# A change to a kernel

A Trainium2 kernel in raw Bass. Each change is traced through the code before it is run; then its result is given, and at the end why.

## The inputs

From the reference program:

~~~python
D_MODEL = 2048
BATCH = 1
SEQ = 256
DEPTH = 2
MIX_WIDTH = D_MODEL
A_HEAD_DIM = 64
A_WIDTH = 3 * D_MODEL // 8
A_Q_HEADS = A_WIDTH // A_HEAD_DIM
A_KV_HEADS = A_Q_HEADS // 3
A_GROUP = A_Q_HEADS // A_KV_HEADS
A_KV_WIDTH = A_KV_HEADS * A_HEAD_DIM
WINDOW = 128
ATTN_BLOCK = 128
ROPE_THETA = 500000.0
ROT_DIM = A_HEAD_DIM // 4
B_WIDTH = D_MODEL // 4
B_CONV_WIDTH = 31
C_HEAD_DIM = 128
C_HEADS = (MIX_WIDTH - A_WIDTH - B_WIDTH) // C_HEAD_DIM
C_WIDTH = C_HEADS * C_HEAD_DIM
C_CONV_WIDTH = 4
CHUNK = 64
EPS = 1e-6
MAX_POS_OFFSET = 4096
COL_SPLITS = (A_WIDTH, A_KV_WIDTH, A_KV_WIDTH, A_WIDTH,
              2 * B_WIDTH, B_WIDTH,
              3 * C_WIDTH, C_HEADS, C_HEADS, C_WIDTH)
IN_COLS = sum(COL_SPLITS)
EXPAND = 2
D_INNER = EXPAND * D_MODEL
PLE_DIM = 256
N_MIXERS = 2
POOL_WINDOWS = (2, 4, 8, 16)
N_POOL_GROUPS = len(POOL_WINDOWS)
POOL_GROUP_DIM = D_INNER // N_POOL_GROUPS
LRU_HEADS = 16
LRU_BLOCK = D_INNER // LRU_HEADS
CONV_WIDTH = 4
def setup_inputs(seed=0):
    out = dict(first_inputs(seed))
    for name, value in second_inputs(seed + 1).items():
        if name != "x":
            out[name + "_2"] = value
    return out
def setup_inputs(seed=0):
    import zlib
    import numpy as np
    out = dict(_drawn_inputs(seed))
    spreads = {}
    factors = {'norm_w': 2.894,
     'q_norm_w': 8.0,
     'k_norm_w': 8.0,
     'sinks': 18.051,
     'b_conv_b': 5.075,
     'b_ln_w': 8.0,
     'b_ln_b': 8.0,
     'b_pw_b': 6.482,
     'c_onorm_w': 5.056,
     'conv_b_2': 26.952,
     'lru_ba_2': 194.001,
     'lru_bx_2': 64.0,
     'g_ple_in_2': 32.84,
     'g_pre_2': 6.934,
     'g_post_2': 8.0,
     'pool_b_2': 8.0,
     'pool_scale_2': 8.0,
     'lru_wa_2': 4.732,
     'g_ple_out_2': 8.0}
    for name, (base, spread) in spreads.items():
        noise = np.random.default_rng([zlib.crc32(name.encode()), seed]).standard_normal(out[name].shape)
        drawn = base * np.exp(spread * noise) if base else spread * noise
        out[name] = __import__('jax').numpy.asarray(drawn.astype(out[name].dtype))
    for name, factor in factors.items():
        out[name] = (out[name] * factor).astype(out[name].dtype)
    return out
~~~

## The kernel

This version passes the check below. Parts that the changes do not touch are left out, as marked.

~~~python
import numpy as np
import concourse.bass as bass
from concourse import mybir
from contextlib import ExitStack
F32 = mybir.dt.float32
F32R = mybir.dt.float32r
I32 = mybir.dt.int32
ALU = mybir.AluOpType
ACT = mybir.ActivationFunctionType
AX = mybir.AxisListType
T = 256
NRAW = 5
# ... lines 13 to 123 left out
def table_order():
    first = ["eps", "norm_w", "ones", "ident", "invf", "b_conv_w", "b_conv_b", "c_conv_w", "c_a_log", "c_dt_bias"]
    return first + [n for n in list(const_columns()) + CHAN + ROW if n not in first]
def column_table():
    at, n = {}, 0
    const = const_columns()
    for name in table_order():
        at[name] = n
        n += const[name].shape[1] if name in const else int(np.prod(SHAPE[name])) // (128 if name in CHAN else 1)
    return at, n
class Signals:
# ... lines 135 to 137 left out
        self.at = {}
        self.bank = {}
# ... lines 140 to 146 left out
    def to(self, name, *key):
        return self.sem[name], self.at[name, key] if self.final else 1
# ... lines 149 to 159 left out
    def wait_ge(self, sem, value):
        if self.seen.get(id(sem), 0) < value:
            self.seen[id(sem)] = value
            self.e.wait_ge(sem, value)
def rest(n):
    for _ in range(n):
# ... lines 166 to 177 left out
    def begin(g, first=False):
# ... lines 179 to 181 left out
def program(nc, wall, tab, pos_d, pT_d, xin, xT_d, gpost_d, gplo_d, xsave, out):
# ... lines 183 to 188 left out
    with ctx:
# ... lines 190 to 215 left out
        PS = ctx.enter_context(nc.psum_tensor("PS", [128, 4096], F32))
        K = Signals(nc, ctx)
        up, to = K.up, K.to
# ... lines 219 to 245 left out
        def sbank(*key):
            i = K.bank.get(key, 0)
            return PS[:, 2048 + 512 * i:2560 + 512 * i]
        ident, ones = tbl("ident"), tbl("ones")
# ... lines 250 to 259 left out
        KB, EG, DS, DI, KD = (sc(o0 + 1536 * k, 1536) for k in range(5))
        SS, VN = CK[:, 0:768], KB[:, 0:768]
        UU, TT_, XX = sc(0, 1536), sc(1536, 1536), sc(3072, 1536)
        TC, UC, XC = TT_[:, 0:768], TT_[:, 768:1536], XX[:, 0:768]
        RV, RW, U2, WT, OC = KB, CV, TT_, XX, DS
# ... lines 265 to 276 left out
        UCS = (Q[:, 15372:16396], Q[:, 20512:21536])
# ... lines 278 to 291 left out
        def six(ap):
            return ap[:, 0:384].rearrange("p (u c) -> p u c", u=6)
# ... lines 294 to 296 left out
        for c, ch in enumerate(chunks):
            count[ch[0], ch[1]] = c
        za_end = {}
        for c, (name, l, k0, nk, c0, n) in enumerate(chunks):
# ... lines 301 to 303 left out
        lru_end = max(c for c, ch in enumerate(chunks) if ch[0] == "w_in_2" and ch[1] == 1)
        pool_end = max(c for c, ch in enumerate(chunks) if ch[0] == "w_in_2" and ch[1] == 0)
# ... lines 306 to 309 left out
        for c, (name, l, k0, nk, c0, n) in enumerate(chunks):
# ... lines 311 to 313 left out
        def sync(e, w):
# ... lines 315 to 317 left out
            for c, (name, l, k0, nk, c0, n) in enumerate(chunks):
                if c == 12:
                    e.dma_start(TB[:, NM:], tab[:, NM:]).then_inc(*up("tab", by=16))
                if c == 8:
                    e.dma_start(TB[:, NH:NM], tab[:, NH:NM]).then_inc(*up("near", by=16))
# ... lines 323 to 338 left out
        def tensor(e, w):
# ... lines 340 to 342 left out
            def mm(o, l, r, start=True, stop=True):
                return e.matmul(o, l, r, start=start, stop=stop, skip_group_check=True)
# ... lines 345 to 364 left out
            class Group:
                def __init__(self, src, ready, ncols, mode, nk):
# ... lines 367 to 369 left out
                    self.bank = [bank(self.g, b) for b in range(4 if mode == "wide" else 2)]
                def feed(self, kts=None, col=0, half=None):
                    c = here["c"]
                    name, l, k0, nk, c0, n = chunks[c]
                    if c in split_no:
                        s = split_no[c] % NSPL
                        hi, lo = (v[:, i, 0:nk * n].rearrange("p (k n) -> p k n", k=nk)
                                  for v, i in ((WH, s), (WL, c % NRAW)))
                        w.wait_ge(*to("lo", c))
# ... lines 379 to 384 left out
                    for kl, kt in enumerate(kts):
# ... lines 386 to 390 left out
                        elif self.mode == "wide":
                            passes = ((lo, x[:, 0]), (hi, x.rearrange("p k t -> p (k t)")))
                        else:
                            passes = ((lo, x[:, 0]), (hi, x[:, 1]), (hi, x[:, 0]))
                        for n_p, (wt, s) in enumerate(passes):
                            first = self.done == 0 and n_p == 0
                            last = self.done == self.nk - 1 and n_p == len(passes) - 1
                            end = kl == nk - 1 and n_p == len(passes) - 1
                            if self.mode == "wide":
                                for j in range(4):
                                    i = mm(self.bank[j][:, 512 - s.shape[1]:512], wt[:, kl, 128 * j:128 * j + 128], s,
                                           start=first, stop=last)
                            elif self.mode == "cm":
                                for j in range(self.ncols // 128):
                                    i = mm(self.bank[j // 2][:, 256 * (j % 2):256 * (j % 2) + 256],
                                           wt[:, kl, col + 128 * j:col + 128 * j + 128], s,
                                           start=first and j % 2 == 0, stop=last)
                            else:
                                for j in range(2):
                                    i = mm(self.bank[j][:, 0:self.ncols], s[:, 128 * j:128 * j + 128],
                                           wt[:, kl, col:col + self.ncols], start=first, stop=last)
# ... lines 412 to 416 left out
                        for _ in range(4 * (kl + 1) // nk - 4 * kl // nk):
# ... lines 418 to 420 left out
                def halves(self, l):
                    c = here["c"]
                    name, _, k0, nk, c0, n = chunks[c]
                    hi, lo = (v[:, i, 0:nk * n].rearrange("p (k n) -> p k n", k=nk)
                              for v, i in ((WH, split_no[c] % NSPL), (WL, c % NRAW)))
                    w.wait_ge(*to("lo", c))
                    for j in range(2):
                        for kl in range(nk):
                            x = self.src(k0 + kl)
                            for n_p, (wt, s) in enumerate(((lo, x[:, 0]), (hi, x[:, 1]), (hi, x[:, 0]))):
                                i = mm(self.bank[j][:, 0:n], s[:, 128 * j:128 * j + 128], wt[:, kl], start=False,
# ... lines 432 to 435 left out
                    for _ in range(4):
# ... lines 437 to 446 left out
            def turn(n, i, *ready):
                w.wait_ge(*to(*ready))
                for k in (4 * i, 4 * i + 2):
                    b = side(("norm", n, k), ("norm_a", n, "xt", k + 1) if n in (1, 2) and i < 3 else
                             ("norm_v", n, "hl", k + 1))
                    for j in range(2):
                        for t in range(2):
                            c = 128 * (k + j)
                            o = e.transpose(b[:, 256 * j + 128 * t:256 * j + 128 * t + 128], X[:, t, c:c + 128], ident)
                    o.then_inc(*up("norm_p", n, k))
            def first_opening():
                g = Group(from_h, lambda kt: [hl_of(0, kt)], 512, "cm", 16)
                b = side(("norm", 0, "rb"), ("norm_a", 0, "rb"))
                for i in range(8):
                    g.feed()
                    w.wait_ge(*to("norm_a", 0, "sq", i))
                    for k in (2 * i, 2 * i + 1):
                        o = mm(b[:, 0:256], ones, SQ0[:, k, :], start=(k == 0), stop=(k == 15))
                o.then_inc(*up("norm_p", 0, "rb"))
            def factors():
                w.wait_ge(*to("near"))
                w.wait_ge(*to("norm_a", 0, "rb"))
                b = side(("norm", 0, "sm"), ("norm_v", 0, "sm"))
                for t in range(2):
                    o = e.transpose(b[:, 128 * t:128 * t + 128], RBT[:, 128 * t:128 * t + 128], ident)
                o.then_inc(*up("norm_p", 0, "sm"))
            def opening(n, *steps, mode="cm"):
                def factors():
# ... lines 475 to 477 left out
                    mm(b[:, 0:256], ones, SM[:, 704:960]).then_inc(*up("norm_p", n, "rb"))
# ... lines 479 to 486 left out
            def decays(l):
# ... lines 488 to 490 left out
                mm(b[:, 0:12], tbl("cum"), gs[:, 12:24])
                mm(b[:, 16:28], ones, gs[:, 12:24], start=False).then_inc(*up("dn_p", l, "gc"))
                for k in range(3):
                    b = side(("dn", l, "eg", k), ("dn_v", l, "di", k), ("dn_a", l, "eg", k))
                    for j in range(4):
                        u = 4 * k + j
                        i = mm(b[:, 128 * j:128 * j + 128], gs[:, 12 + u:13 + u].to_broadcast([128, 128]),
                               tbl("cum"), start=(j == 0))
                    i.then_inc(*up("dn_p", l, "eg", k))
            def delta_net(l):
# ... lines 501 to 503 left out
                for k in range(6):
                    b = side(("dn", l, "ss", k), ("dn_a", l, "ln", k))
                    mm(b, ones, sq[:, 512 * k:512 * k + 512]).then_inc(*up("dn_p", l, "ss", k))
                yield from rest(11)
                for k in range(3):
                    b = side(("dn", l, "bt", k), ("dn_v", l, "kb", k))
                    for j in range(4):
                        u = 4 * k + j
                        i = mm(b[:, 128 * j:128 * j + 128], gs[:, u:u + 1].to_broadcast([128, 128]), ident,
                               start=(j == 0))
                    i.then_inc(*up("dn_p", l, "bt", k))
                yield from rest(8)
                for k in range(3):
                    for which, rhs_ in (("kk", KB), ("kq", CQ)):
                        b = side(("dn", l, which, k), ("dn_v", l, which, k))
                        w.wait_ge(*to("dn_v", l, "kb", 2))
                        for j in range(4):
                            us = slice(128 * (4 * k + j), 128 * (4 * k + j) + 128)
                            i = mm(b[:, 128 * j:128 * j + 128], CK[:, us], rhs_[:, us], start=(j == 0))
                        i.then_inc(*up("dn_p", l, which, k))
                    yield
                yield from rest(2)
                lo, hi = slice(0, 64), slice(64, 128)
# ... lines 527 to 535 stand in the diff
                    for rows, at, near, wide, first in blocks(k):
                        i = mm(b[rows, at], UU[rows, wide], ident[rows, rows], start=first)
                    i.then_inc(*up("dn_p", l, "tu", k))
                yield
                w.wait_ge(*to("dn_a", l, "cs", 3))
                w.wait_ge(*to("dn_a", l, "cs", 4))
                for src, which in ((CV, "tv"), (CK, "tk")):
                    for k in range(3):
                        b = side(("dn", l, which, k), ("dn_v", l, which, k))
                        for j in range(4):
                            us = slice(128 * (4 * k + j), 128 * (4 * k + j) + 128)
                            i = e.transpose(b[:, 128 * j:128 * j + 128], src[:, us], ident)
                        i.then_inc(*up("dn_p", l, which, k))
                    yield from rest(2)
# ... lines 550 to 557 stand in the diff
                    if m == 4:
                        w.wait_ge(*to("dn_a", l, "tu", 1))
                    else:
# ... lines 561 to 568 stand in the diff
                    yield from rest(2)
                    for k in range(2):
                        w.wait_ge(*to("dn_v", l, "x", m, k))
# ... lines 572 to 580 stand in the diff
                for k in range(2):
                    b = side(("dn", l, "x", 128, k), ("dn_v", l, "x", 128, k))
                    for u in range(6 * k, 6 * k + 6):
                        i = mm(b[hi, 64 * (u % 6):64 * (u % 6) + 64], DS[lo, 128 * u + 64:128 * u + 128],
                               TC[lo, 64 * u:64 * u + 64], start=(u % 6 == 0))
                    i.then_inc(*up("dn_p", l, "x", 128, k))
                upper_of_lower(64)
                yield from rest(2)
                for k in range(2):
                    w.wait_ge(*to("dn_v", l, "x", 128, k))
                    w.wait_ge(*to("dn_a", l, "u", 64, k))
                    b = side(("dn", l, "u", 128, k), ("dn_v", l, "u", 128, k))
                    for u in range(6 * k, 6 * k + 6):
                        i = mm(b[lo, 64 * (u % 6):64 * (u % 6) + 64], XC[hi, 64 * u:64 * u + 64],
                               UU[hi, 128 * u + 64:128 * u + 128], start=(u % 6 == 0))
                    i.then_inc(*up("dn_p", l, "u", 128, k))
                yield from rest(2)
                w.wait_ge(*to("dn_v", l, "u", 128, 1))
                for k in range(3):
                    b = side(("dn", l, "uv", k), ("dn_a", l, "uv", k))
                    for j in range(4):
                        us = slice(128 * (4 * k + j), 128 * (4 * k + j) + 128)
                        i = mm(b[:, 128 * j:128 * j + 128], UU[:, us], RV[:, us], start=(j == 0))
                    i.then_inc(*up("dn_p", l, "uv", k))
                for k in range(2):
                    b = side(("dn", l, "wk", k), ("dn_a", l, "wk", k))
                    for h in range(3 * k, 3 * k + 3):
                        us = slice(256 * h + 128, 256 * h + 256)
                        i = mm(b[:, 128 * (h % 3):128 * (h % 3) + 128], RW[:, us], UU[:, us], start=(h % 3 == 0))
                    i.then_inc(*up("dn_p", l, "wk", k))
                yield from rest(2)
                def of(t, h):
                    return slice(256 * h + 128 * t, 256 * h + 128 * t + 128)
                w.wait_ge(*to("dn_a", l, "uv", 2))
                for k in range(2):
                    b = side(("dn", l, "kv", k), ("dn_a", l, "s", k))
                    for h in range(3 * k, 3 * k + 3):
                        i = mm(b[:, 128 * (h % 3):128 * (h % 3) + 128], KD[:, of(0, h)], U2[:, of(0, h)],
                               start=(h % 3 == 0))
                    i.then_inc(*up("dn_p", l, "kv", k))
                for k in range(2):
                    b = side(("dn", l, "o", 0, k), ("dn_a", l, "o", 0, k))
                    for h in range(3 * k, 3 * k + 3):
                        i = mm(b[:, 128 * (h % 3):128 * (h % 3) + 128], U2[:, of(0, h)], DI[:, of(0, h)],
# ... lines 625 to 628 left out
                for k in range(2):
                    b = side(("dn", l, "ws", k), ("dn_v", l, "vn", k))
                    for h in range(3 * k, 3 * k + 3):
                        i = mm(b[:, 128 * (h % 3):128 * (h % 3) + 128], WT[:, of(1, h)], SS[:, 128 * h:128 * h + 128],
# ... lines 633 to 636 left out
                for k in range(2):
                    b = side(("dn", l, "o", 1, k), ("dn_a", l, "o", 1, k))
                    for h in range(3 * k, 3 * k + 3):
                        o = b[:, 128 * (h % 3):128 * (h % 3) + 128]
                        hs = slice(128 * h, 128 * h + 128)
                        mm(o, SS[:, hs], CQ[:, of(1, h)], start=(h % 3 == 0), stop=False)
                        i = mm(o, VN[:, hs], DI[:, of(1, h)], start=False)
# ... lines 644 to 646 left out
                for k in range(3):
                    b = side(("dn", l, "on", k), ("dn_a", l, "on", k))
                    mm(b, ones, DI[:, 512 * k:512 * k + 512]).then_inc(*up("dn_p", l, "on", k))
            def conformer(l):
# ... lines 651 to 653 left out
                for m in range(4):
                    i = mm(b[:, 0:256], ones, ACC[:, m, :], start=(m == 0), stop=(m == 3))
# ... lines 656 to 659 left out
                for m in range(4):
                    i = mm(b[:, 0:256], ones, CFT[:, 256 * m:256 * m + 256], start=(m == 0), stop=(m == 3))
                i.then_inc(*up("cf_p", l, "var"))
                yield
            def attention(l):
# ... lines 665 to 670 left out
                for k in range(5):
                    b = side(("at", l, "qt", k), ("at_a", l, "qt", k))
                    for j in range(2):
                        n = 2 * k + j
                        for t in range(2):
                            src = q4[:, t, 2 * n:2 * n + 2, :].rearrange("p a d -> p (a d)") if n < 6 else \
                                kr[:, t, n - 6, :, :].rearrange("p r d -> p (r d)")
                            i = e.transpose(b[:, 256 * j + 128 * t:256 * j + 128 * t + 128], src, ident)
                    i.then_inc(*up("at_p", l, "qt", k))
                yield from rest(3)
                def scores(q):
                    w.wait_ge(*to("at_a", l, "qt", 4))
                    for h in range(4 * q, 4 * q + 4):
                        b = side(("at", l, "s", h), ("at_v", l, "s", h))
                        b0 = 64 * (h % 2)
                        mm(b[:, 0:128], qt[b0:b0 + 64, h // 2, 0:128], kt2[b0:b0 + 64, h // 3, 0:128])
                        mm(b[:, 128:384], qt[b0:b0 + 64, h // 2, 128:256], kt2[b0:b0 + 64, h // 3, 0:256],
                           start=False).then_inc(*up("at_p", l, "s", h))
                def turned(q):
                    w.wait_ge(*to("at_v", l, "p", q))
                    for n in range(3 * q, 3 * q + 3):
                        b = side(("at", l, "turn", n), ("at_a" if n % 2 else "at_v", l, "turn", n))
                        for j in range(4):
                            u = 4 * n + j
                            i = e.transpose(b[:, 128 * j:128 * j + 128], AP_[:, 128 * u:128 * u + 128], ident)
                        i.then_inc(*up("at_p", l, "turn", n))
# ... lines 697 to 700 left out
                turned(0)
# ... lines 702 to 704 left out
                turned(1)
                yield from rest(8)
                turned(2)
# ... lines 708 to 712 left out
                for n in range(3):
                    b = side(("at", l, "av", n), ("at_v", l, "av", n))
                    for j in range(2):
                        for q in range(2):
                            h = 4 * n + 2 * j + q
                            o = b[64 * q:64 * q + 64, 256 * j:256 * j + 256]
                            vs = slice(64 * (h // 3), 64 * (h // 3) + 64)
                            mm(o[:, 0:128], av[:, 0, vs], s3[:, h, 0:128], start=(j == 0))
                            mm(o[:, 128:256], av[:, 0, vs], s3[:, h, 128:256], start=False, stop=False)
                            i = mm(o[:, 128:256], av[:, 1, vs], s3[:, h, 256:384], start=False)
                    i.then_inc(*up("at_p", l, "av", n))
                yield
            def block1(l):
# ... lines 726 to 734 left out
                dc = begin(decays(l), first=True)
                for _ in range(3):
                    proj(l, 512)
                finish(dc)
                dn = begin(delta_net(l), first=True)
# ... lines 740 to 755 left out
                for g in (ga, gb):
                    for _ in range(3):
# ... lines 758 to 785 left out
            def pool_layer():
                assert here["g"] + 1 == POOL_G[0]
                def load_u(g):
                    if g:
                        proj(2, 512, "wide")
                    else:
                        opening(2, (3, "ev_v", 39))
                    proj(2, 512, "wide")
                load_u(0)
                for g in range(4):
                    proj(2, 512, "wide")
                    proj(2, 512, "wide")
                    if g > 0:
                        out_part(0, g - 1)
                    for i in range(2):
                        Group(lambda kt: D[:, kt], lambda kt: [("d_v", g, kt // 4)], 512, "wide",
# ... lines 802 to 805 left out
            def lru_layer():
                def gates(n):
# ... lines 808 to 814 left out
                    for k0 in (0, 4):
                        wt = W[:, c % NRAW, :].rearrange("p (k n) -> p k n", k=8)[:, k0:k0 + 4, :]
                        for kl in range(2):
                            for h in range(2):
                                for j in range(2):
                                    i = mm(bank(g, k0 // 2 + h)[:, 256 * j:256 * j + 256],
# ... lines 821 to 827 left out
                    for _ in range(4):
# ... lines 829 to 833 left out
                for n in range(8):
                    if n < 7:
                        proj(4, 512, "wide")
                        proj(4, 512, "wide")
# ... lines 838 to 842 left out
                proj(4, 512, "wide")
                out_part(1, 3, halves=2)
            def post(l, n):
# ... lines 846 to 854 left out
                for _ in range(3):
# ... lines 856 to 864 left out
        def scalar(e, w):
# ... lines 866 to 876 left out
            def high(c):
# ... lines 878 to 883 left out
                e.activation(WH[:, s % NSPL, 0:m], W[:, c % NRAW, 0:m], ACT.Copy).then_inc(*up("hi", c))
# ... lines 885 to 921 left out
            def turned(n, k, dst, *name):
                w.wait_ge(*to("norm_p", n, k))
                for j in range(2):
                    act(dst[:, k + j, :], sbank("norm", n, k)[:, 256 * j:256 * j + 256], ACT.Copy,
                        "norm_a", n, *name, k + j, scale=TB[:, gain[n] + k + j:gain[n] + k + j + 1], lag=j)
# ... lines 927 to 976 left out
            def decays(l, g4):
# ... lines 978 to 988 left out
                for k in range(3):
                    cs = slice(512 * k, 512 * k + 512)
# ... lines 991 to 1082 left out
            def attention(l):
# ... lines 1084 to 1108 left out
                def turned(q):
                    for n in range(3 * q, 3 * q + 3):
                        if n % 2:
                            w.wait_ge(*to("at_p", l, "turn", n))
                            act(AS[:, 512 * n:512 * n + 512], sbank("at", l, "turn", n), ACT.Copy,
                                "at_a", l, "turn", n)
# ... lines 1115 to 1231 left out
            def load_gain(l, i):
                cs = slice(512 * i, 512 * i + 512)
                e.dma_start(GP[:, cs], gpost_d[l:l + 1, cs].to_broadcast([128, 512])).then_inc(
# ... lines 1235 to 1391 left out
            def post(l, n):
# ... lines 1393 to 1418 left out
                def sigmoid(i, t, gi):
                    cs = slice(512 * i, 512 * i + 512)
                    act(O[:, t, cs], bank(gi, t), ACT.Sigmoid, *(("ev_a", gi) if t else ("post_a", "sg", l, i)),
# ... lines 1422 to 1451 left out
        def vector(e, w):
# ... lines 1453 to 1463 left out
            def tt(o, a, b, op, *sig, lag=0):
                before(lag)
                e.tensor_tensor(o, a, b, op).then_inc(*after(sig))
# ... lines 1467 to 1487 left out
            def low(c):
# ... lines 1489 to 1491 left out
                w.wait_ge(*to("hi", c))
                e.tensor_tensor(WL[:, c % NRAW, 0:m], W[:, c % NRAW, 0:m], WH[:, s % NSPL, 0:m].bitcast(F32),
                                ALU.subtract).then_inc(*up("lo", c))
            def tick(again=False):
# ... lines 1496 to 1498 left out
                for _ in range(4):
                    pump()
            def group(n):
                for _ in range(n):
# ... lines 1503 to 1506 left out
            def total(sid):
# ... lines 1508 to 1510 left out
                reduce(SM[:, 8:10], SM[:, 0:8].rearrange("p (t g) -> p t g", t=2), ALU.add, "norm_v", "sum", sid)
            gain = {0: AT["norm_w"], 1: AT["norm_w"] + 16, 2: AT["g_pre_2"], 3: AT["g_ple_in_2"],
                    4: AT["g_pre_2"] + 16, 5: AT["g_ple_in_2"] + 16}
            def lower(n, i):
                for k in range(4 * i, 4 * i + 4):
                    w.wait_ge(*to("norm_a", n, "hh", k | 1))
                    stt(HL[:, k, :], sbank("norm", n, k - k % 2)[:, 256 * (k % 2):256 * (k % 2) + 256],
# ... lines 1518 to 1542 left out
            def first_opening():
# ... lines 1544 to 1546 left out
                for _ in range(3):
# ... lines 1548 to 1552 left out
            def opening(n, sid):
# ... lines 1554 to 1561 left out
                for t in range(2):
                    ts(DIAG[:, t, :], ident, SM[:, 10 + t:11 + t], None, ALU.mult, None,
                       *(("norm_v", n, "diag") if t else ()), lag=t)
                for _ in range(1 if n == 4 else 2):
                    tick()
                w.wait_ge(*to("norm_p", n, "rb"))
                copy(RBT[:, :], sbank("norm", n, "rb")[:, 0:256], "norm_v", n, "rb")
# ... lines 1569 to 1575 left out
            def summed(dst, g):
                w.wait_ge(*to("ev_a", g))
                for b in range(2):
                    tt(dst(b), dst(b), sums(g, b, 1), ALU.add, lag=b)
                for b in range(2):
                    tt(dst(b), dst(b), rb(2), ALU.mult, *(("ev_v", g) if b else ()), lag=1)
            def rope_tables():
                posf, ang, kk = SM[:, 12:14], SM[:, 16:32], SM[:, 32:48]
                w.wait_ge(*to("near"))
# ... lines 1585 to 1592 left out
                for shift, add, dst in ((0.0, 0.0, ROPE[:, 0:16]), (0.25, float(np.float32(np.pi / 2)), ROPE[:, 16:32])):
                    ts(kk, ang, float(1 / (2 * np.pi)), shift, ALU.mult, ALU.add)
                    ts(kk, kk, MAGIC, None, ALU.add, None)
                    ts(kk, kk, -MAGIC, None, ALU.add, None)
                    stt(dst, kk, -C1, ang, ALU.mult, ALU.add)
                    stt(dst, kk, -C2, dst, ALU.mult, ALU.add)
                    stt(dst, kk, -C3, dst, ALU.mult, ALU.add)
                    ts(dst, dst, add, lim, ALU.add, ALU.min)
                    ts(dst, dst, -lim, None, ALU.max, None, *(("norm_v", "rope") if shift else ()))
            def softplus(o, x, s, n, *ready):
                e_, z, q = s[:, 0:n], s[:, n:2 * n], s[:, 2 * n:3 * n]
                w.wait_ge(*to(*ready))
                ts(z, e_, 2.0, None, ALU.add, None)
# ... lines 1606 to 1610 left out
                for k in (15, 13, 11, 9, 7, 5, 3):
                    stt(e_, e_, 1.0 / k, q, ALU.add, ALU.mult)
                yield
                stt(e_, e_, 1.0, z, ALU.add, ALU.mult)
                ts(e_, e_, 2.0, None, ALU.mult, None)
                stt(o, x, 0.0, e_, ALU.max, ALU.add)
            def taps(l, i, n):
# ... lines 1618 to 1620 left out
                for k in range(3):
                    for m in range(n):
                        wk = TB[:, wo + 18 * k + 4 * i + m:wo + 18 * k + 4 * i + m + 1]
                        end = ("dn_v", l, "tap", i) if k == 2 and m == n - 1 else ()
                        stt(CT[:, 4 * i + m, :], RAW[:, 4 * i + m, k:k + 256], wk, CT[:, 4 * i + m, :], ALU.mult,
                            ALU.add, *end, lag=n - 1 if k else m)
                        yield
            bt, gcs, gls, kdw = gs[:, 0:12], gs[:, 36:48], gs[:, 48:60], gs[:, 72:84]
            def decays(l):
                w.wait_ge(*to("dn_a", l, "th"))
                ts(bt, gs[:, 84:96], 0.5, 0.5, ALU.mult, ALU.add, "dn_v", l, "beta")
                w.wait_ge(*to("tab"))
                a3 = gs[:, 132:144].rearrange("p (h t) -> p h t", h=6)
                tt(a3, a3, row("c_dt_bias", l).unsqueeze(2).to_broadcast([128, 6, 2]), ALU.add, "dn_v", l, "adt")
# ... lines 1635 to 1640 left out
                copy(pair(gs[:, 36:60]), pair(sbank("dn", l, "gc")[:, 0:32])[:, :, 0:12], "dn_v", l, "gc")
                tt(kdw, gls, gcs, ALU.subtract, "dn_v", l, "kdw")
                for k in range(3):
                    w.wait_ge(*to("dn_p", l, "eg", k))
                    for j in range(4):
                        u = 4 * k + j
                        ts(DI[:, 128 * u:128 * u + 128], sbank("dn", l, "eg", k)[:, 128 * j:128 * j + 128],
# ... lines 1648 to 1651 left out
            def delta_net(l):
# ... lines 1653 to 1660 left out
                tt(u12(DS), u12(DI), tbl("strict").unsqueeze(1).to_broadcast([128, 12, 128]), ALU.mult)
# ... lines 1662 to 1664 left out
                for k in range(3):
                    cs = slice(512 * k, 512 * k + 512)
                    w.wait_ge(*to("dn_p", l, "bt", k))
                    tt(KB[:, cs], CK[:, cs], sbank("dn", l, "bt", k), ALU.mult, "dn_v", l, "kb", k, lag=k)
                yield from rest(4)
                for k in range(3):
                    cs = slice(512 * k, 512 * k + 512)
                    w.wait_ge(*to("dn_p", l, "kk", k))
                    tt(DS[:, cs], sbank("dn", l, "kk", k), DS[:, cs], ALU.mult, "dn_v", l, "kk", k)
                    w.wait_ge(*to("dn_p", l, "kq", k))
                    tt(DI[:, cs], sbank("dn", l, "kq", k), DI[:, cs], ALU.mult, "dn_v", l, "kq", k, lag=1)
                    tt(quad(UU[:, cs]), quad(DS[:, cs]), tbl("lv2").unsqueeze(1).to_broadcast([128, 4, 128]), ALU.mult,
                       lag=1)
                    tt(quad(UU[:, cs]), quad(UU[:, cs]), ident.unsqueeze(1).to_broadcast([128, 4, 128]), ALU.add,
# ... lines 1679 to 1684 left out
                    return v[:, 4 * k:4 * k + 4].unsqueeze(2).to_broadcast([128, 4, 128])
                for k in range(3):
                    cs = slice(512 * k, 512 * k + 512)
                    w.wait_ge(*to("dn_p", l, "tv", k))
                    tt(quad(RV[:, cs]), quad(sbank("dn", l, "tv", k)), per(bt, k), ALU.mult, "dn_v", l, "tv", k, lag=k)
                yield from rest(2)
                w.wait_ge(*to("dn_a", l, "kdw"))
                for k in range(3):
                    cs = slice(512 * k, 512 * k + 512)
                    w.wait_ge(*to("dn_p", l, "tk", k))
                    for t, dst, v, sig in ((1, RW, gs[:, 60:72], ()), (0, KD, kdw, ("dn_v", l, "tk", k))):
                        tt(heads(dst)[:, 2 * k:2 * k + 2, t, :], quad(sbank("dn", l, "tk", k))[:, t::2, :],
                           v.rearrange("p (h t) -> p h t", t=2)[:, 2 * k:2 * k + 2, t].unsqueeze(2).to_broadcast(
                               [128, 2, 128]), ALU.mult, *sig, lag=2 * k + 1 - t)
                yield from rest(2)
                for m in LEVELS[:-1]:
                    for k in range(2):
                        w.wait_ge(*to("dn_p", l, "x", m, k))
                        tt(six(XC[:, 384 * k:384 * k + 384]), six(sbank("dn", l, "x", m, k)),
                           tbl(f"lv{m}", 64).unsqueeze(1).to_broadcast([128, 6, 64]), ALU.mult, "dn_v", l, "x", m, k,
                           lag=k)
                    yield from rest(2)
                    for k in range(2):
                        cs = slice(384 * k, 384 * k + 384)
                        w.wait_ge(*to("dn_p", l, "t", m, k))
                        tt(TC[:, cs], TC[:, cs], sbank("dn", l, "t", m, k)[:, 0:384], ALU.add, "dn_v", l, "t", m, k,
                           lag=k)
                    yield from rest(2)
                for k in range(2):
                    w.wait_ge(*to("dn_p", l, "x", 128, k))
                    copy(XC[64:128, 384 * k:384 * k + 384], sbank("dn", l, "x", 128, k)[64:128, 0:384],
                         "dn_v", l, "x", 128, k, lag=k)
                yield from rest(2)
                for k in range(2):
                    w.wait_ge(*to("dn_p", l, "u", 128, k))
                    copy(corner(UU, 0, 1)[:, 6 * k:6 * k + 6, :], six(sbank("dn", l, "u", 128, k)[0:64, :]),
                         "dn_v", l, "u", 128, k, lag=k)
                yield from rest(2)
                yield from rest(6)
                w.wait_ge(*to("dn_a", l, "uv", 2))
                for k in range(2):
                    w.wait_ge(*to("dn_p", l, "ws", k))
                    tt(three(VN[:, 384 * k:384 * k + 384]), heads(U2)[:, 3 * k:3 * k + 3, 1, :],
                       three(sbank("dn", l, "ws", k)), ALU.subtract, "dn_v", l, "vn", k, lag=k)
                yield from rest(9)
                w.wait_ge(*to("dn_a", l, "onr"))
                stt(OC, OC, TB[:, AT["c_onorm_w"] + l:AT["c_onorm_w"] + l + 1], KD, ALU.mult, ALU.mult)
                yc = Y[:, 10:16, :].rearrange("p i c -> p (i c)")
                w.wait_ge(*to("dn_a", l, "zc", 1))
                tt(yc, yc, OC, ALU.mult, "dn_v", l, "y")
            def conformer(l):
# ... lines 1736 to 1739 left out
                ts(yb, yb, 0.5, 0.5, ALU.mult, ALU.add)
# ... lines 1741 to 1743 left out
                for k in range(30):
                    for m in range(4):
                        wk = TB[:, wo + 4 * k + m:wo + 4 * k + m + 1]
                        end = ("cf_v", l, "taps") if k == 29 and m == 3 else ()
                        stt(ACC[:, m, :], HB[:, m, k:k + 256], wk, ACC[:, m, :], ALU.mult, ALU.add, *end,
# ... lines 1749 to 1754 left out
                stt(ACC, sbank("cf", l, "mu")[:, 0:256].unsqueeze(1).to_broadcast([128, 4, 256]), -1.0 / 512, ACC,
                    ALU.mult, ALU.add, "cf_v", l, "mu")
# ... lines 1757 to 1760 left out
            def attention(l):
                qk3 = QK.rearrange("p (n d) -> p n d", d=64)
                w.wait_ge(*to("at_a", l, "sq"))
                reduce(sm[:, 0:32], SQ.rearrange("p (n d) -> p n d", d=64), ALU.add, "at_v", l, "ss")
# ... lines 1765 to 1785 left out
                tt(x2, r4[2], r4[3], ALU.add, lag=1)
# ... lines 1787 to 1795 left out
                def scores(q):
                    hs = slice(4 * q, 4 * q + 4)
                    for h in range(4 * q, 4 * q + 4):
                        w.wait_ge(*to("at_p", l, "s", h))
                        stt(s3[:, h, :], sbank("at", l, "s", h)[:, 0:384], 0.125, tbl("amask", 384), ALU.mult, ALU.add,
                            "at_v", l, "s", h, lag=h % 4)
                    for b_, (c0, c1) in enumerate(parts):
# ... lines 1803 to 1807 left out
                def weights(q):
                    hs = slice(4 * q, 4 * q + 4)
                    w.wait_ge(*to("at_a", l, "es", q))
                    tt(den[:, :, hs], den[:, :, hs], es[:, :, hs], ALU.add)
                    recip(den[:, :, hs], den[:, :, hs])
                    for b_, (c0, c1) in enumerate(parts):
# ... lines 1814 to 1816 left out
                def turned(q):
                    for n in range(3 * q, 3 * q + 3):
                        if n % 2 == 0:
                            w.wait_ge(*to("at_p", l, "turn", n))
                            copy(AS[:, 512 * n:512 * n + 512], sbank("at", l, "turn", n), "at_v", l, "turn", n,
                                 lag=1 if n > 3 * q + 1 else 0)
# ... lines 1823 to 1827 left out
                turned(0)
# ... lines 1829 to 1832 left out
                turned(1)
# ... lines 1834 to 1836 left out
                turned(2)
                yield from rest(4)
                for n in range(3):
# ... lines 1840 to 1842 left out
                    tt(ya, ya, sbank("at", l, "av", n), ALU.mult, "at_v", l, "av", n, lag=n)
                yield
            def block1(l):
# ... lines 1846 to 1852 left out
                if not l:
                    w.wait_ge(*to("norm_p", 0, "sm"))
                    copy(SM[:, 10:12], sbank("norm", 0, "sm")[:, 0:256:128], "norm_v", 0, "sm")
# ... lines 1856 to 1863 left out
                dc = begin(decays(l), first=True)
                for i in range(5):
# ... lines 1866 to 1868 left out
                    if i == 2:
                        finish(dc)
                        dn = begin(delta_net(l), first=True)
# ... lines 1872 to 1886 left out
                for m in range(4):
                    stt(Y[:, 6 + m, :], bank(g, m // 2)[:, 256 * (m % 2):256 * (m % 2) + 256],
                        tb("b_pw_b", 4 * l + m), Y[:, 6 + m, :], ALU.add, ALU.mult, *(("ev_v", g) if m == 3 else ()),
# ... lines 1890 to 1895 left out
                def add_x(i, g):
                    w.wait_ge(*to("back", l))
                    for t in range(2):
                        v = X[:, t, 512 * i:512 * i + 512]
                        tt(v, v, bank(g, t), ALU.add, *(("ev_v", g) if t else ()), lag=t)
# ... lines 1901 to 1903 left out
                for _ in range(6):
# ... lines 1905 to 1914 left out
            def out_part(l, g, halves=1):
                for hf in range(halves):
                    if halves == 2 and hf:
                        finish(here["last"])
                    for i in range(4):
                        gi = group(2 // halves)
                        cs = slice(512 * i, 512 * i + 512)
                        if g:
                            for t in range(2):
                                tt(O[:, t, cs], O[:, t, cs], bank(gi, t), ALU.add, *(("ev_v", gi) if t else ()), lag=t)
                        if g == 3 and hf == halves - 1:
                            w.wait_ge(*to("norm_a", "ss", 3 + 4 * l, i, 1))
                            w.wait_ge(*to(f"gpost{i}", l))
                            for t in range(2):
                                tt(O[:, t, cs], O[:, t, cs], GP[:, cs], ALU.mult, lag=1)
            def pool_layer():
                def windows(g, i):
                    src, k = PU, 1
                    for s in range(g + 1):
                        dst = (PA, PB)[s % 2]
                        tt(dst[:, :, 16:272], src[:, :, 16:272], src[:, :, 16 - k:272 - k], ALU.add)
# ... lines 1936 to 1970 left out
                for g in range(4):
# ... lines 1972 to 1977 left out
                    for i in range(2):
                        gi = group(2)
                        finish(here["z"])
                        for j in range(4):
                            n = 4 * i + j
                            w.wait_ge(*to("ev_a", gi))
                            stt(MIX[:, j, :], bank(gi, j)[:, 256:512], tb("pool_b_2", 8 * g + n), MIX[:, j, :],
                                ALU.add, ALU.add, lag=j)
# ... lines 1986 to 1992 left out
            def lru_layer():
                wo = AT["conv_w_2"]
                def conv(n):
# ... lines 1996 to 1998 left out
                    for k in range(3):
                        yield from rest(4)
                        for m in range(4):
                            i = 4 * n + m
                            wk = TB[:, wo + 32 * k + i:wo + 32 * k + i + 1]
                            stt(ucv[:, m, :], RAWL[:, m, k:k + 256], wk, ucv[:, m, :], ALU.mult, ALU.add,
                                *(("uc_v", n) if k == 2 and m == 3 else ()), lag=3 if k else m)
                def chain(n, gi):
# ... lines 2007 to 2010 left out
                    UC = UCS[n % 2]
# ... lines 2012 to 2026 left out
                    for k, c_ in enumerate(cut):
                        w.wait_ge(*to("step_a", "rt", n, k))
                        tt(IG[:, c_], IG[:, c_], TA[:, c_], ALU.mult)
                        for j in range(m * k, m * (k + 1)):
                            js = slice(256 * j, 256 * j + 256)
                            before(j - m * k)
                            e.tensor_tensor_scan(TA[:, js], R[:, js], IG[:, js], 0.0, ALU.mult, ALU.add).then_inc(
# ... lines 2034 to 2075 left out
            def post(l, n):
                total(3 + 4 * l)
                w.wait_ge(*to("norm_a", "rstd", 3 + 4 * l))
                for i in range(4):
                    cs = slice(512 * i, 512 * i + 512)
# ... lines 2081 to 2116 left out
                for i in range(4):
                    cs = slice(512 * i, 512 * i + 512)
# ... lines 2119 to 2133 left out
        for f, _ in engines:
# ... lines 2135 to 2138 left out
        def _(e):
            sync(e, Waits(e))
        @block.tensor
        def _(e):
            tensor(e, Waits(e))
        @block.vector
        def _(e):
            vector(e, Waits(e))
        @block.scalar
        def _(e):
# ... lines 2149 to 2191 left out
~~~

## The check

Each version is built for the chip and then run in the instruction-level simulator with its race detector on. The run must end, and the outputs must be finite and agree with the reference within bounds. A version can fail by a data race, a semaphore race, a deadlock, NaN or inf, wrong values, a read of memory that it has not written, or a refusal by the build. The simulator fills memory that was never written with NaN and refuses most reads of bytes that still belong to an earlier tile. The race detector takes semaphore waits and drains, with what follows from them, as order. Queue order serves between TensorE's matmuls and transposes, except in the row-tile case below; on another engine it does not order a compute instruction's write after an earlier compute instruction's read, whatever the distance. It also counts as data races, when nothing orders them, two engines on one PSUM bank and 32-partition quadrant, reads included; two matmuls from different row tiles of one tiling mode into one bank and quadrant; and two Pool instructions in which different Q7 cores both read or both write the same 16 partitions, the cores being counted from each operand's start partition. A wait on an engine's compute instruction covers its earlier compute instructions. Most reads of SBUF or PSUM bytes last written under another tensor's name are refused, padding included.

## Change 1, to the kernel above

~~~diff
--- before.py
+++ after.py
@@ -527,9 +527,14 @@
                 def blocks(k):
                     for u in range(6 * k, 6 * k + 6):
                         for r, rows in enumerate((lo, hi)):
-                            here_ = slice(64 * (u % 6), 64 * (u % 6) + 64)
+                            at = slice(64 * (u % 6), 64 * (u % 6) + 64)
                             near, wide = slice(64 * u, 64 * u + 64), slice(128 * u + 64 * r, 128 * u + 64 * r + 64)
-                            yield rows, here_, near, wide, u % 6 == 0
+                            yield rows, at, near, wide, u % 6 == 0
+                def turned(k):
+                    for u in range(6 * k, 6 * k + 6):
+                        for r in range(2):
+                            c = 64 * (2 * (u // 2) + r)
+                            yield (lo, hi)[u % 2], slice(c - 384 * k, c - 384 * k + 64), slice(c, c + 64)
                 for k in range(2):
                     b = side(("dn", l, "tu", k), ("dn_a", l, "tu", k))
                     w.wait_ge(*to("dn_v", l, "uu", 1 + k))
@@ -550,8 +555,14 @@
                 def upper_of_lower(m):
                     for k in range(2):
                         b = side(("dn", l, "tr", m, k), ("dn_a", l, "u", m, k))
-                        for rows, at, near, wide, first in blocks(k):
-                            i = mm(b[rows, at], TC[rows, near], ident[rows, rows], start=first)
+                        if m == 64:
+                            for rows, at, near, wide, first in blocks(k):
+                                i = mm(b[rows, at], TC[rows, near], ident[rows, rows], start=first)
+                        else:
+                            for q in range(3 * k, 3 * k + 3):
+                                for r, rows in enumerate((lo, hi)):
+                                    c = 128 * (q - 3 * k) + 64 * r
+                                    i = e.transpose(b[:, c:c + 64], TC[rows, 128 * q:128 * q + 128], ident[rows, rows])
                         i.then_inc(*up("dn_p", l, "tr", m, k))
                 for m in LEVELS[:-1]:
                     w.wait_ge(*to("dn_v", l, "kk", 2))
@@ -561,8 +572,10 @@
                         w.wait_ge(*to("dn_v", l, "t", m // 2, 1))
                     for k in range(2):
                         b = side(("dn", l, "x", m, k), ("dn_v", l, "x", m, k))
-                        for rows, at, near, wide, first in blocks(k):
-                            i = mm(b[rows, at], DS[rows, wide], TC[rows, near], start=first)
+                        for (rows, at, near, wide, first), (to_, there, _) in zip(blocks(k), turned(k)):
+                            if m == 4:
+                                to_, there = rows, at
+                            i = mm(b[to_, there], DS[rows, wide], TC[rows, near], start=first)
                         i.then_inc(*up("dn_p", l, "x", m, k))
                     if m > 4:
                         upper_of_lower(m // 2)
@@ -572,9 +585,11 @@
                         if m > 4:
                             w.wait_ge(*to("dn_a", l, "u", m // 2, k))
                         b = side(("dn", l, "t", m, k), ("dn_v", l, "t", m, k))
-                        for rows, at, near, wide, first in blocks(k):
-                            i = mm(b[rows, at], UC[rows, near] if m > 4 else UU[rows, wide], XC[rows, near],
-                                   start=first)
+                        for (rows, at, near, wide, first), (from_, _, there) in zip(blocks(k), turned(k)):
+                            if m == 4:
+                                i = mm(b[rows, at], UU[rows, wide], XC[rows, near], start=first)
+                            else:
+                                i = mm(b[rows, at], UC[from_, there], XC[from_, there], start=first)
                         i.then_inc(*up("dn_p", l, "t", m, k))
                     yield from rest(2)
                 w.wait_ge(*to("dn_v", l, "t", 64, 1))
~~~

### Trace

1. The diff, hunk by hunk.
- Hunk 1: in `blocks`, `here_` becomes `at`, a pure rename. A new generator `turned(k)` yields, per (u, r), a half `(lo, hi)[u % 2]`, a bank column slice and a buffer column slice.
- Hunk 2: `upper_of_lower(m)` keeps the old matmuls for m == 64. For other m it issues `e.transpose(b[:, c:c + 64], TC[rows, 128 * q:128 * q + 128], ident[rows, rows])` into the side bank of `("dn", l, "tr", m, k)`.
- Hunk 3: the "x" matmuls for m > 4 write `b[to_, there]` and still contract over `DS[rows, wide]` and `TC[rows, near]`.
- Hunk 4: the "t" matmuls for m > 4 contract over `UC[from_, there]` and `XC[from_, there]` and write `b[rows, at]`.
- No semaphore, wait, buffer or bank key is added or removed.

2. Does `turned` line up with `blocks` under `zip`? Both loop u over 6k..6k+5 and then r over 0, 1, so each yields 12 items. By hand for k = 0:
- u=0 r=0: blocks (lo, 0:64), turned (lo, 0:64).
- u=0 r=1: blocks (hi, 0:64), turned (lo, 64:128).
- u=1 r=0: blocks (lo, 64:128), turned (hi, 0:64).
- u=1 r=1: blocks (hi, 64:128), turned (hi, 64:128).
- u=3 r=0: c = 64*(2+0) = 128, turned (hi, 128:192).
- u=5 r=1: c = 64*5 = 320, turned (hi, 320:384).

For k = 1, u=6 r=0 gives c = 384, bank column 0 and buffer column 384. u=11 r=1 gives c = 704, bank 320:384 and buffer 704:768. All slices lie within 384 bank columns and 768 buffer columns, and the twelve (half, slice) pairs are distinct. The index map is a permutation.

3. Do the transposes produce the layout that "t" reads? For q = 0, r = 0 the input is `TC[lo, 0:128]`, holding u=0 and u=1 side by side. The output is 128 partitions by 64 columns: u=0 transposed on lo, u=1 transposed on hi, at columns 0:64. `turned` names (lo, 0:64) for u=0 r=0 and (hi, 0:64) for u=1 r=0, so the places match. For q = 5, r = 1, c = 128*2+64 = 320, which matches u=10 and u=11. Input [64,128], identity [64,64] and output [128,64] agree in shape, and input and identity start on the same partition half. As operands these are legal. The copy from "tr" into UC is in omitted scalar lines; the whole-bank form fits, but nothing is rested on it.

4. "x", level m = 4, where `to_, there = rows, at`. For u=0 r=0 the rows are lo and the output is `b[lo, 0:64]`. For r=1 the rows are hi and the output is `b[hi, 0:64]`. Row half lo only ever writes partitions 0-63, row half hi only 64-127. Different row tiles therefore keep to different quadrants, and each half gets its own `start=first` at u=0. This level is as before.

5. "x", level m = 8, k = 0: which row tile writes which quadrants?
- u=0 r=0: stationary `DS[lo, 0:64]`, moving `TC[lo, 0:64]`, row tile at partition 0, output `b[lo, 0:64]`.
- u=0 r=1: stationary `DS[hi, 64:128]`, moving `TC[hi, 0:64]`, row tile at partition 64, output `b[lo, 64:128]`.

Both have K = 64 and M = 64, one tiling mode. Both write partitions 0-63 of the same side bank, back to back, and no wait stands between them: the loop body is the `mm` alone and `then_inc` follows only the last. Does TensorE queue order close this? The check excepts row tiles from that order and names two matmuls from different row tiles into one bank and quadrant as a data race. The Trainium skill's PSUM page says likewise that different row tiles may not access one bank at once and that software must keep them apart; it measured the collision error for such pairs. Disjoint columns do not help, since the unit is bank and quadrant. This is a race at the first pair.

6. Same loop, the start flags. `start=first` is u % 6 == 0, which covers u=0 with r=0 and r=1. Under the new map both land on lo. On lo the second start clears the bits of columns 0:64, but nothing later adds there, so its data stands. On hi the first write is u=1 with start False. The PSUM page of the Trainium skill says a matmul without the first flag adds wherever the written bit is set. No start reaches partitions 64-127 in this group, and this bank's bits there come from the earlier groups. So at m = 8 the odd-u products on hi are added to stale values. That is a second fault: finite but wrong numbers. At u=10 or 11 the picture is the same: start False throughout.

7. The new transposes, m = 4, k = 0, q = 0. r=0 reads rows lo and writes `b[:, 0:64]`; r=1 reads rows hi and writes `b[:, 64:128]`. Each has K = 64 and covers all four quadrants of one bank, from row tiles 0 and 64 in turn, with nothing between. The race of step 5 recurs here, now on every quadrant. The middle trip q = 1 (columns 128:192 and 192:256) and the last q = 2 (256:320 and 320:384) alternate in the same manner.

8. "t", m = 8, k = 0. u=0 r=0 contracts over lo into `b[lo, 0:64]`; u=0 r=1 over lo into `b[hi, 0:64]`; u=1 r=0 over hi into `b[lo, 64:128]`. The third comes from row tile 64 into partitions 0-63, which row tile 0 wrote two instructions earlier. Again a cross-row-tile pair. The start flags are sound here: u=0 reaches both lo and hi.

9. Remaining waits. The "x" loop still sits behind `to("dn_v", l, "t", m // 2, 1)`, "t" behind `("dn_v", l, "x", m, k)` and `("dn_a", l, "u", m // 2, k)`. UC and XC are read in the same column halves, k = 0 in 0:384, k = 1 in 384:768, so the per-k waits still cover them. Increment counts are unchanged, so no deadlock or semaphore race arises from the diff. The mask `lv{m}` spans 128 partitions; whether both halves hold the same pattern is in left-out lines and does not decide the outcome.

10. Forecast. The builder has nothing visible to refuse: shapes, partitions and memories are legal. The first fault met is the cross-row-tile pair in "x" at m = 8, u = 0, present on every schedule because both instructions sit adjacent on one queue with no wait. The missing start on the hi half gives wrong values, but those show only when outputs are compared, after the race detector has spoken. A data race is the expected first failure, with wrong values as the alternative.

Verdict before the run: it fails with a data race (chance of passing: 3 in 100).

### Result

The version failed with a data race.

~~~text
PsumBankConflict: PSUM bank conflict (core 0): PE WRITE(PS) and the earlier PE WRITE(PS) both use PSUM bank 5, partitions 0-31, and nothing orders them: the earlier instruction is PE instruction #1983 and engine PE is only synchronized with PE instructions through #1958. PSUM collision: two Tensor Engine matmuls from different row tiles (stationary operands at SBUF partitions 0 and 64, tiling mode 64x64) write the same PSUM bank quadrant (partitions 0-63 and 0-63) without ordering. The PE array runs different row tiles of one tiling mode concurrently; on trn2 this is NRT error 1004 (PSUM_COLLISION) at 4 or more fp32 columns per matmul and silently wrong sums at 1-2 columns.
Prior Instruction I-2985 :  PE Matmult wait:S[s_dn_v]>=36 out=[dt.float32@PS_set+2560:[[4096, 64], [1, 64]]] in=[dt.float32@Q_set+5632:[[22320, 64], [1, 64]], dt.float32@Q_set+16438:[[22320, 64], [1, 64]]] start_tensor_calc=True stop_tensor_calc=True tile_size=(64, 64) tile_position=(0, 0) 
Current Instruction I-2986 :  PE Matmult out=[dt.float32@PS_set+2624:[[4096, 64], [1, 64]]] in=[dt.float32@Q_set+1434112:[[22320, 64], [1, 64]], dt.float32@Q_set+1444982:[[22320, 64], [1, 64]]] start_tensor_calc=True stop_tensor_calc=True tile_size=(64, 64) tile_position=(64, 0) 
~~~

## Trying a fix

Steps 5, 7 and 8 found it: instructions I-2985 and I-2986 are the first m = 8 "x" pair, row tiles 0 and 64 in bank 5. Each shared bank needs its row tiles split by a completion wait, and the "x" hi half needs step 6's missing start.

~~~diff
--- before.py
+++ after.py
@@ -553,4 +553,7 @@
                         i.then_inc(*up("dn_p", l, which, k))
                     yield from rest(2)
+                def between(i, *key):
+                    i.then_inc(*up("dn_p", l, "row", *key))
+                    w.wait_ge(*to("dn_p", l, "row", *key))
                 def upper_of_lower(m):
                     for k in range(2):
@@ -560,6 +563,8 @@
                                 i = mm(b[rows, at], TC[rows, near], ident[rows, rows], start=first)
                         else:
-                            for q in range(3 * k, 3 * k + 3):
-                                for r, rows in enumerate((lo, hi)):
+                            for r, rows in enumerate((lo, hi)):
+                                if r:
+                                    between(i, "tr", m, k)
+                                for q in range(3 * k, 3 * k + 3):
                                     c = 128 * (q - 3 * k) + 64 * r
                                     i = e.transpose(b[:, c:c + 64], TC[rows, 128 * q:128 * q + 128], ident[rows, rows])
@@ -573,8 +578,13 @@
                     for k in range(2):
                         b = side(("dn", l, "x", m, k), ("dn_v", l, "x", m, k))
-                        for (rows, at, near, wide, first), (to_, there, _) in zip(blocks(k), turned(k)):
-                            if m == 4:
-                                to_, there = rows, at
-                            i = mm(b[to_, there], DS[rows, wide], TC[rows, near], start=first)
+                        for tile in (lo, hi):
+                            if tile == hi and m > 4:
+                                between(i, "x", m, k)
+                            for (rows, at, near, wide, first), (to_, there, _) in zip(blocks(k), turned(k)):
+                                if rows != tile:
+                                    continue
+                                if m == 4:
+                                    to_, there = rows, at
+                                i = mm(b[to_, there], DS[rows, wide], TC[rows, near], start=(there.start == 0))
                         i.then_inc(*up("dn_p", l, "x", m, k))
                     if m > 4:
@@ -586,9 +596,14 @@
                             w.wait_ge(*to("dn_a", l, "u", m // 2, k))
                         b = side(("dn", l, "t", m, k), ("dn_v", l, "t", m, k))
-                        for (rows, at, near, wide, first), (from_, _, there) in zip(blocks(k), turned(k)):
-                            if m == 4:
-                                i = mm(b[rows, at], UU[rows, wide], XC[rows, near], start=first)
-                            else:
-                                i = mm(b[rows, at], UC[from_, there], XC[from_, there], start=first)
+                        for tile in (lo, hi):
+                            if tile == hi and m > 4:
+                                between(i, "t", m, k)
+                            for (rows, at, near, wide, first), (from_, _, there) in zip(blocks(k), turned(k)):
+                                if (rows if m == 4 else from_) != tile:
+                                    continue
+                                if m == 4:
+                                    i = mm(b[rows, at], UU[rows, wide], XC[rows, near], start=first)
+                                else:
+                                    i = mm(b[rows, at], UC[from_, there], XC[from_, there], start=first)
                         i.then_inc(*up("dn_p", l, "t", m, k))
                     yield from rest(2)
~~~

Each bank now takes all writes of row tile 0, then a wait on their completion, then those of row tile 64. The starts in "x" fall on the first write of each half, before any column it must keep. New risks are the six-column-block layout of the left-out scalar copy, equal mask halves, and the added "dn_p" counts, which the left-out Signals lines likely number by key. None looks strong. Chance of passing: 84 in 100.

The patched version passed the check.

The run confirms that the row-tile waits and new starts pass together; no run tested them apart, and the patched version was not run on a chip. "Each bank now takes" is too wide: "x" and "t" at m = 4 and "tr" at m = 64 have no such wait. The patch cures the fault and keeps the transposes. It gives up overlap of row tiles within the split banks; one row tile per bank would also do.

## Why change 1 failed

The deciding rule stands in the check and the message: queue order does not serve across row tiles of one tiling mode in one bank and quadrant. The old lines were protected because output half followed row half. The fault is real on a chip: the Trainium skill's PSUM page measured error 1004 for such pairs at 4 or more fp32 columns per matmul, and these have 64.

The trace in hindsight. Step 5 decided it.

The last sentence of step 6 goes too far: u=10 lands on lo, where the start at u=6 cleared the bits, so it overwrites, and of the two only u=11 has the second fault. Recounted: the twelve slices of step 2, c = 320 for q = 5 in step 3, and the pairs in steps 7 and 8 hold.

Step 6's second fault, no start on hi, follows from the code and the PSUM page, but no run showed it; which earlier group set that bank's bits is left open there. The patched version lacks it, since `start=(there.start == 0)` starts both halves. Steps 7 and 8 name further races that the first run never reached; the patched version removes both with a wait between the row tiles. Step 3's UC copy and step 9's mask rest on left-out lines. The patched version keeps the layout that both steps assume and passed, which fits them, though the lines themselves stay unseen.

To carry over. When a change redirects matmul outputs to other partitions, list for each PSUM bank and quadrant the start partition of every stationary operand that writes there, since queue order does not cover different row tiles of one tiling mode. Where they differ within one tiling mode, put a completion wait or an explicit drain between the row tiles or keep them in separate banks or quadrants. Then check that each quadrant where a group must not add to old values still gets a start before the writes it has to keep.
